# A change to a kernel

A Trainium2 kernel in Tile. Each change is traced through the code before it is run; then its result is given, and at the end why.

## The inputs

From the reference program:

~~~python
D_MODEL = 1024
BATCH = 1
SEQ = 512
DEPTH = 2
DA_HEADS = 4
DA_HEAD_DIM = 64
DA_V_DIM = 2 * DA_HEAD_DIM
DA_QK = 2 * DA_HEADS * DA_HEAD_DIM
DA_WIDTH = DA_HEADS * DA_V_DIM
DIL_GROUPS = ((128, 1), (512, 4), (2048, 16))
DB_HEADS = 8
DB_HEAD_DIM = 64
DB_WIDTH = DB_HEADS * DB_HEAD_DIM
N_BRANCH = 2
FFN_HIDDEN = -(-8 * D_MODEL // (3 * 256)) * 256
ROPE_THETA = 10000.0
Q_BLOCK = 128
NORM_EPS = 1e-6
SUBLN_EPS = 1e-5
NEG_INF = -1e30
IN_SIZES = [DA_QK, DA_QK, DA_WIDTH] + [DB_WIDTH] * (3 * len(DIL_GROUPS)) + [N_BRANCH * D_MODEL]
IN_COLS = sum(IN_SIZES)
kernel_name = "hybrid_diffattn_dilated_swiglu_encoder"
_drawn_inputs = setup_inputs
def setup_inputs(seed: int = 0) -> dict:
    key = jax.random.key(seed)
    ks = jax.random.split(key, 14)
    f32 = jnp.float32
    def nrm(k, shape, scale):
        return jax.random.normal(k, shape, f32) * scale
    def gain(k, shape):
        return 1.0 + 0.05 * jax.random.normal(k, shape, f32)
    return {
        "x": jax.random.normal(ks[0], (BATCH, SEQ, D_MODEL), f32),
        "w_in": nrm(ks[1], (DEPTH, D_MODEL, IN_COLS), D_MODEL ** -0.5),
        "w_a": nrm(ks[2], (DEPTH, DA_WIDTH, D_MODEL), DA_WIDTH ** -0.5),
        "w_b": nrm(ks[3], (DEPTH, DB_WIDTH, D_MODEL), DB_WIDTH ** -0.5),
        "w_out": nrm(ks[4], (DEPTH, D_MODEL, D_MODEL), D_MODEL ** -0.5),
        "lam": nrm(ks[5], (DEPTH, 4, DA_HEAD_DIM), 0.1),
        "subln_g": gain(ks[6], (DEPTH, DA_V_DIM)),
        "norm_mix_pre": gain(ks[7], (DEPTH, D_MODEL)),
        "norm_mix_post": gain(ks[8], (DEPTH, D_MODEL)),
        "w_gate_up": nrm(ks[9], (DEPTH, D_MODEL, 2 * FFN_HIDDEN), D_MODEL ** -0.5),
        "w_down": nrm(ks[10], (DEPTH, FFN_HIDDEN, D_MODEL), FFN_HIDDEN ** -0.5),
        "norm_ffn_pre": gain(ks[11], (DEPTH, D_MODEL)),
        "norm_ffn_post": gain(ks[12], (DEPTH, D_MODEL)),
    }
def setup_inputs(seed=0):
    import zlib
    import numpy as np
    out = dict(_drawn_inputs(seed))
    spreads = {}
    factors = {}
    for name, (base, spread) in spreads.items():
        noise = np.random.default_rng([zlib.crc32(name.encode()), seed]).standard_normal(out[name].shape)
        drawn = base * np.exp(spread * noise) if base else spread * noise
        out[name] = __import__('jax').numpy.asarray(drawn.astype(out[name].dtype))
    for name, factor in factors.items():
        out[name] = (out[name] * factor).astype(out[name].dtype)
    return out
~~~

## The kernel

This version passes the check below.

~~~python
import math
from collections import deque
from contextlib import ExitStack, nullcontext
import concourse.bass as bass
import concourse.tile as tile
from concourse import mybir
from concourse._compat import with_exitstack
F32 = mybir.dt.float32
F32R = mybir.dt.float32r
AF = mybir.ActivationFunctionType
ALU = mybir.AluOpType
AX = mybir.AxisListType
PSUM = bass.MemoryType.PSUM
DRAM = bass.MemoryType.DRAM
P = 128
D = 1024
S = 512
SPLIT_PRI = 400
DELAY = (1, 3, 1, 1, 2)
KT = D // P
NT = S // P
HID = 2816
NH = HID // P
DH = 64
NORM_EPS = 1e-6
SUBLN_EPS = 1e-5
WIN_START = (0, 64, 192, 256)
@with_exitstack
def encoder_trunk_kernel(
    ctx: ExitStack,
    tc: tile.TileContext,
    x, w_in, w_a, w_b, w_out, lam, subln_g, norm_mix_pre, norm_mix_post,
    w_gate_up, w_down, norm_ffn_pre, norm_ffn_post,
    cos_t, sin_t, mask1, mask23, ident_d,
    out,
):
    nc = tc.nc
    depth = w_in.shape[0]
    pp = ctx.enter_context(tc.tile_pool(name="pp", bufs=1))
    ps = ctx.enter_context(tc.tile_pool(name="ps", bufs=4, space=PSUM))
    dp = ctx.enter_context(tc.tile_pool(name="dp", bufs=1, space=DRAM))
    cnt = [0]
    def nm(s):
        cnt[0] += 1
        return f"{s}_{cnt[0]}"
    def pj(shape=(P, S)):
        return ps.tile(list(shape), F32, tag="pj", name=nm("pj"), bufs=3)
    def at(i, shape=(P, S)):
        return ps.tile(list(shape), F32, tag=f"at{i}", name=nm("at"), bufs=1)
    def m4(shape, dt=F32):
        return pp.tile(list(shape), dt, tag="m4", name=nm("m4"), bufs=8)
    def small(n):
        return pp.tile([P, n], F32, tag=f"sm{n}", name=nm("sm"), bufs=8)
    ident = pp.tile([P, P], F32, tag="ident", name="ident")
    mhalf = pp.tile([P, 8], F32, tag="mhalf", name="mhalf")
    nc.vector.memset(mhalf, -0.5)
    def rstd_of(ss, n, scale, eps):
        t = small(n)
        nc.vector.tensor_scalar(out=t, in0=ss, scalar1=scale, scalar2=eps, op0=ALU.mult, op1=ALU.add)
        r = small(n)
        nc.gpsimd.tensor_tensor(out=r, in0=t, in1=mhalf[:, 0:n], op=ALU.pow)
        return r
    def bcast_row(row, n):
        t = m4([P, n])
        nc.sync.dma_start(out=t, in_=row.unsqueeze(0).to_broadcast([P, n]))
        return t
    def load_raw(srcs):
        raw = pp.tile([P, 2048], F32, tag="raw", name=nm("raw"), bufs=2)
        o = 0
        for s in srcs:
            k, c = s.shape[1], s.shape[2]
            nc.sync.dma_start(out=raw[:, o:o + k * c].rearrange("p (k c) -> p k c", k=k), in_=s)
            o += k * c
        return raw
    def split_part(raw, mode, i, scale=None):
        src = {
            "rope": lambda: raw.rearrange("p (g two j) -> p two g j", two=2, j=32)[:, i],
            "cols": lambda: raw.rearrange("p (k two c) -> p two k c", two=2, c=P)[:, i],
            "half": lambda: raw[:, i * 1024:(i + 1) * 1024],
        }[mode]()
        hi = pp.tile([P, 1024], F32R, tag="wh", name=nm("whi"), bufs=8)
        lo = pp.tile([P, 1024], F32R, tag="wh", name=nm("wlo"), bufs=8)
        w = {"rope": 32, "cols": P, "half": 1024}[mode]
        def shp(t):
            return t if mode == "half" else t.rearrange("p (g j) -> p g j", j=w)
        if scale is None:
            nc.scalar.copy(out=shp(hi), in_=src)
            nc.vector.tensor_tensor(out=shp(lo), in0=src, in1=shp(hi.bitcast(F32)), op=ALU.subtract)
        else:
            nc.scalar.activation(out=shp(hi), in_=src, func=AF.Copy, scale=scale)
            nc.vector.scalar_tensor_tensor(out=shp(lo), in0=src, scalar=scale, in1=shp(hi.bitcast(F32)),
                                           op0=ALU.mult, op1=ALU.subtract)
        return hi, lo
    def split(raw, mode, scale=None, pri=SPLIT_PRI):
        with (tc.high_priority(offset=pri) if pri else nullcontext()):
            return [split_part(raw, mode, i, scale) for i in range(2)]
    def mm3(o, pairs, lo=0, hi=None):
        n = len(pairs)
        for i, (ah, al, bh, bl) in list(enumerate(pairs))[lo:hi]:
            nc.tensor.matmul(o, ah, bh, start=(i == 0), stop=False)
            nc.tensor.matmul(o, ah, bl, start=False, stop=False)
            nc.tensor.matmul(o, al, bh, start=False, stop=(i == n - 1))
    class Stream:
        def __init__(self, specs):
            self.specs, self.raws, self.ready = iter(specs), deque(), deque()
        def load(self):
            spec = next(self.specs, None)
            if spec is not None:
                self.raws.append((spec, load_raw(spec[0])))
        def cut(self):
            if not self.raws:
                self.load()
            if not self.raws:
                return
            (_, mode, scale, held), raw = self.raws.popleft()
            self.load()
            if held is None:
                self.ready.append(split(raw, mode, scale))
                return
            res = []
            for kk in range(2):
                hi, lo = held()
                rk = raw[:, kk * D:(kk + 1) * D]
                nc.scalar.copy(out=hi, in_=rk)
                nc.vector.tensor_tensor(out=lo, in0=rk, in1=hi.bitcast(F32), op=ALU.subtract)
                res.append((hi, lo))
            self.ready.append(res)
        def get(self):
            while len(self.ready) < 2 and (self.raws or not self.ready):
                n = len(self.ready)
                self.cut()
                if len(self.ready) == n:
                    break
            return self.ready.popleft()
    attq = []
    clock = [0]
    def att_push(gen, delay, alone=False):
        attq.append([gen, clock[0] + delay, alone])
    def att_step():
        clock[0] += 1
        done = []
        for job in attq:
            if clock[0] < job[1] or (job[2] and job is not attq[0]):
                break
            try:
                draining = next(job[0])
            except StopIteration:
                done.append(job)
                draining = True
            if not draining:
                break
        for job in done:
            attq.remove(job)
    def drive(gen):
        while True:
            try:
                next(gen)
            except StopIteration as done:
                return done.value
            att_step()
    def ws_gen(lhs, rhs, o2=None):
        o2 = [pj(), pj()] if o2 is None else o2
        nk = len(rhs)
        for i in range(2):
            pairs = [lhs(i, k) + rhs[k] for k in range(nk)]
            for h in range(0, nk, 4):
                mm3(o2[i], pairs, h, h + 4)
                yield
        return o2
    def wcols(l, w, c0, n=256):
        return w[l].rearrange("(k p) c -> p k c", p=P)[:, :, c0:c0 + n]
    def ws_halves(jobs, tok_halves, between={}):
        step = S // tok_halves
        outs = [[pj(), pj()], [pj(), at(0)]]
        made = {}
        for hf in range(tok_halves):
            sl = slice(hf * step, (hf + 1) * step)
            for jn, (o2, job) in enumerate(zip(outs, jobs)):
                lhs, rhs = made[jn] = made.get(jn) or job()
                for i in range(2):
                    mm3(o2[i][:, sl], [lhs(i, k) + (rh[:, sl], rl[:, sl]) for k, (rh, rl) in enumerate(rhs)])
                if (hf, jn) in between:
                    between[hf, jn]()
        return outs
    def lhs_cols(w):
        return lambda i, k: tuple(t[:, k * P:(k + 1) * P] for t in w[i])
    def lhs_wide(w):
        return lambda i, k: tuple(t[:, k * 256 + i * P: k * 256 + (i + 1) * P] for t in w)
    def class_rows(t, n):
        return t.rearrange("(t s r) c -> r s t c", s=4, r=4)[n]
    def rows_in(xt, src, n, permuted):
        if permuted:
            for s in range(4):
                nc.sync.dma_start(out=xt[32 * s:32 * s + 32, :], in_=class_rows(src, n)[s])
        else:
            nc.sync.dma_start(out=xt, in_=src[n * P:(n + 1) * P, :])
    def prenorm_scale(xt, t, g):
        ss = small(1)
        nc.scalar.activation(out=t, in_=xt, func=AF.Square, accum_out=ss)
        r = rstd_of(ss, 1, 1.0 / D, NORM_EPS)
        nc.vector.scalar_tensor_tensor(out=t, in0=xt, scalar=r, in1=g, op0=ALU.mult, op1=ALU.mult)
    def prenorm_turn(n, t, hTh, hTl):
        for j in range(2):
            tp = pj((P, 4, P)) if 2 * n + j < 3 else at(2 * n + j - 3, (P, 4, P))
            for q in range(4):
                nc.tensor.transpose(tp[:, q, :], t[:, (4 * j + q) * P:(4 * j + q + 1) * P], ident)
            hv = hTh[:, 4 * j:4 * j + 4, n * P:(n + 1) * P]
            nc.scalar.copy(out=hv, in_=tp)
            nc.vector.tensor_tensor(out=hTl[:, 4 * j:4 * j + 4, n * P:(n + 1) * P], in0=tp,
                                    in1=hv.bitcast(F32), op=ALU.subtract)
    def postnorm_tile(n, pe, src, g, dst, src_perm, dst_perm):
        xt = m4([P, D])
        rows_in(xt, src, n, src_perm)
        t = m4([P, D])
        ss2 = small(2)
        for e in range(2):
            sl = slice(e * S, (e + 1) * S)
            nc.scalar.activation(out=junk, in_=pe[e], func=AF.Square, accum_out=ss2[:, e:e + 1])
            nc.vector.tensor_tensor(out=t[:, sl], in0=pe[e], in1=g[:, sl], op=ALU.mult)
        ss = small(1)
        nc.vector.tensor_tensor(out=ss, in0=ss2[:, 0:1], in1=ss2[:, 1:2], op=ALU.add)
        r = rstd_of(ss, 1, 1.0 / D, NORM_EPS)
        nc.vector.scalar_tensor_tensor(out=xt, in0=t, scalar=r, in1=xt, op0=ALU.mult, op1=ALU.add)
        if dst_perm:
            for s in range(4):
                nc.sync.dma_start(out=class_rows(dst, n)[s], in_=xt[32 * s:32 * s + 32, :])
        else:
            nc.sync.dma_start(out=dst[n * P:(n + 1) * P, :], in_=xt)
        return xt, t
    def new_hT():
        hTh = pp.tile([P, KT, S], F32R, tag="hTh", name=nm("hTh"))
        hTl = pp.tile([P, KT, S], F32R, tag="hTl", name=nm("hTl"))
        return hTh, hTl
    def act_stationary(nk, lhs, post, turn, next_jobs):
        accs = [[pj(), pj()], [pj(), at(0)], [at(1), at(2)], [at(3), at(4)]]
        nch = nk // 2
        held = []
        def step(n, e, k, hi, lo):
            ah, al = lhs(k, n)
            sl = slice(e * S, (e + 1) * S)
            o = accs[n][e]
            nc.tensor.matmul(o, ah, hi[:, sl], start=(k == 0), stop=False)
            nc.tensor.matmul(o, al, hi[:, sl], start=False, stop=False)
            nc.tensor.matmul(o, ah, lo[:, sl], start=False, stop=(k == nk - 1))
        for c in range(nch):
            ks = [(2 * c + kk,) + w for kk, w in enumerate(stream.get())]
            if c >= nch - 2:
                held += ks
                continue
            for kk in ks:
                for n in range(NT):
                    for e in range(2):
                        step(n, e, *kk)
        for n in range(NT):
            for e in range(2):
                for kk in held:
                    step(n, e, *kk)
                if turn is not None and e == 0 and n >= 2:
                    turn(n - 2)
            post(n, accs[n])
        if turn is None:
            return None
        return ws_halves(next_jobs, 2, {(0, 0): lambda: turn(2), (0, 1): lambda: turn(3)})
    def hT_pairs(hT):
        return [(hT[0][:, k, :], hT[1][:, k, :]) for k in range(KT)]
    xs = [dp.tile([S, D], F32, tag=f"xs{i}", name=f"xs{i}") for i in range(2)]
    x0 = x[0]
    yo = out[0]
    big_alloc, act_alloc = [None], [None]
    GB = 3 * 512
    ZC = GB + 3 * 1536
    def specs():
        def win(l, c0, mode, sc=None):
            return [wcols(l, w_in, c0)], mode, sc, None
        def qkv(l, cq, ck, cv):
            return [win(l, cq, "rope", 0.125), win(l, ck, "rope"), win(l, cv, "half")]
        def rows(w, nk, alloc):
            wk = w.rearrange("(k p) c -> p k c", p=P)
            return [([wk[:, 2 * c:2 * c + 2, :]], "half", None, (lambda: alloc[0]()) if c == nk // 2 - 2 else None)
                    for c in range(nk // 2)]
        for l in range(depth):
            for u in range(2):
                yield from qkv(l, 256 * u, 512 + 256 * u, 1024 + 256 * u)[(1 if l == 0 and u == 0 else 0):]
            for u in range(2):
                for gi in range(3):
                    b = GB + gi * 1536 + 256 * u
                    q, k, v = qkv(l, b, b + 512, b + 1024)
                    yield from (k, v, q) if gi == 0 else (q, k, v)
            def gates(c):
                return [win(l, ZC + 256 * c, "cols"), win(l, ZC + D + 256 * c, "cols")]
            def branches(c):
                return [([wcols(l, w_a, 256 * c), wcols(l, w_b, 256 * c)], "half", None, None)]
            yield from gates(0) + gates(1) + branches(0) + branches(1)
            for c in (2, 3):
                yield from gates(c) + branches(c)
            yield from rows(w_out[l], KT, big_alloc)
            for c in range(HID // 256):
                for off in (0, HID):
                    yield [wcols(l, w_gate_up, off + 256 * c)], "cols", None, None
            yield from rows(w_down[l], NH, act_alloc)
    stream = Stream(specs())
    ctx.enter_context(tc.manual_schedule(engines={mybir.EngineType.PE}))
    junk = pp.tile([P, S], mybir.dt.bfloat16, tag="junk", name="junk")
    warm = small(1)
    nc.scalar.activation(out=warm, in_=mhalf[:, 0:1], func=AF.Exp)
    hT = new_hT()
    xt0 = []
    first_raw = []
    for n in range(NT):
        xt0.append(m4([P, D]))
        rows_in(xt0[n], x0, n, True)
        if n == 0:
            g = bcast_row(norm_mix_pre[0], D)
            nc.sync.dma_start(out=ident, in_=ident_d)
        if n == 1:
            first_raw.append(load_raw([wcols(0, w_in, 0)]))
    first_w = []
    ts0 = [m4([P, D]) for n in range(NT)]
    with tc.manual_schedule(engines={mybir.EngineType.Activation, mybir.EngineType.DVE}):
        prenorm_scale(xt0[0], ts0[0], g)
        prenorm_scale(xt0[1], ts0[1], g)
        prenorm_turn(0, ts0[0], *hT)
        first_w.append(split_part(first_raw[0], "rope", 0, 0.125))
        prenorm_turn(1, ts0[1], *hT)
        first_w.append(split_part(first_raw[0], "rope", 1, 0.125))
        prenorm_scale(xt0[2], ts0[2], g)
        prenorm_scale(xt0[3], ts0[3], g)
    hrhs = hT_pairs(hT)
    first = ws_halves([lambda: (lhs_cols(first_w), hrhs), lambda: (lhs_cols(stream.get()), hrhs)], 2,
                      {(0, 0): lambda: prenorm_turn(2, ts0[2], *hT), (0, 1): lambda: prenorm_turn(3, ts0[3], *hT)})
    for l in range(depth):
        lam_init = 0.8 - 0.6 * math.exp(-0.3 * l)
        hTh, hTl = hT
        hrhs = hT_pairs(hT)
        mid = ExitStack()
        ap = mid.enter_context(tc.tile_pool(name=f"ap{l}", bufs=1))
        inner = ExitStack()
        ip = inner.enter_context(tc.tile_pool(name=f"ip{l}", bufs=1))
        cosb = ip.tile([P, S], F32, tag="cos", name=nm("cos"))
        sinb = ip.tile([P, S], F32, tag="sin", name=nm("sin"))
        def rt():
            return ip.tile([P, 2, S], F32, tag="r", name=nm("r"), bufs=3)
        def op(dt=F32R):
            return ip.tile([P, 2, S], dt, tag="op", name=nm("op"), bufs=9)
        def et(shape=(P, S), dt=F32):
            return ip.tile(list(shape), dt, tag="e", name=nm("e"), bufs=8)
        def rope(o2, natural, pair):
            tmp = rt()
            for dst, src in ((pair, (0, 1)), (tmp, (1, 0))):
                tb = cosb if dst is pair else sinb
                for i in range(2):
                    u = o2[src[i]]
                    if natural:
                        nc.vector.tensor_tensor(out=dst[:, i].rearrange("p (t s r) -> p r s t", s=4, r=4),
                                                in0=u.rearrange("p (r s t) -> p r s t", r=4, s=4),
                                                in1=tb.rearrange("p (r s t) -> p r s t", r=4, s=4), op=ALU.mult)
                    else:
                        nc.vector.tensor_tensor(out=dst[:, i], in0=u, in1=tb, op=ALU.mult)
            nc.gpsimd.tensor_tensor(out=pair[:, 0], in0=pair[:, 0], in1=tmp[:, 0], op=ALU.subtract)
            nc.gpsimd.tensor_tensor(out=pair[:, 1], in0=pair[:, 1], in1=tmp[:, 1], op=ALU.add)
            return pair
        def move(dst, src):
            nc.sync.dma_start(out=dst.bitcast(F32) if dst.dtype == F32R else dst,
                              in_=src.bitcast(F32) if src.dtype == F32R else src)
        def big(shape=(P, 4, S), dt=F32R):
            return ap.tile(list(shape), dt, tag="big", name=nm("big"), bufs=4)
        oaT = [big() for i in range(2)]
        def proj_qk(which, first):
            if first is None:
                return (yield from ws_gen(lhs_cols(stream.get()), hrhs))
            if which == 0:
                nc.sync.dma_start(out=cosb, in_=cos_t)
                nc.sync.dma_start(out=sinb, in_=sin_t)
            return first[which]
        def proj_v():
            w2 = stream.get()
            v = m4([P, NT, 256])
            for n2 in range(2):
                o = pj((P, 2, 256))
                for i in range(2):
                    ns = slice((2 * n2 + i) * P, (2 * n2 + i + 1) * P)
                    mm3(o[:, i, :], [(hTh[:, k, ns], hTl[:, k, ns]) +
                                     tuple(t[:, (k % 4) * 256:(k % 4 + 1) * 256] for t in w2[k // 4])
                                     for k in range(KT)])
                    yield
                nc.scalar.copy(out=v[:, 2 * n2:2 * n2 + 2, :], in_=o)
            return v
        def split_of(which, natural, first=None):
            pair = rope((yield from proj_qk(which, first)), natural, rt())
            hi, lo = op(), op()
            nc.scalar.copy(out=hi, in_=pair)
            nc.vector.tensor_tensor(out=lo, in0=pair, in1=hi.bitcast(F32), op=ALU.subtract)
            return hi, lo
        def qk_scores(parts, qs, ks):
            n = len(parts)
            for j, (q, k) in enumerate(parts):
                for half in range(2):
                    for c in range(4):
                        r = slice(32 * c, 32 * c + 32)
                        yield c, q[r, half, qs], k[r, half, ks], j + half == 0, j + half == n
        def parts_of(q, k):
            return [(q[0], k[0]), (q[0], k[1]), (q[1], k[0])]
        def da_proj(first):
            q = yield from split_of(0, False, first)
            k = yield from split_of(1, False, first)
            return parts_of(q, k), (yield from proj_v())
        def da_attn(u, qk, v):
            st = [dict() for _ in range(NT)]
            def scores(n):
                o = [at(c) for c in range(4)]
                for c, q, k, first, last in qk_scores(qk, slice(n * P, (n + 1) * P), slice(0, S)):
                    nc.tensor.matmul(o[c], q, k, start=first, stop=last)
                st[n].update(a=[], r=[])
                for h in range(2):
                    nmx, den, es = small(2), small(2), []
                    for c in range(2):
                        oc = o[2 * h + c]
                        nc.vector.tensor_reduce(out=nmx[:, c:c + 1], in_=oc, axis=AX.X, op=ALU.max, negate=True)
                        e = et()
                        nc.scalar.activation(out=e, in_=oc, func=AF.Exp, bias=nmx[:, c:c + 1],
                                             accum_out=den[:, c:c + 1])
                        es.append(e)
                    r = small(2)
                    nc.vector.reciprocal(out=r, in_=den)
                    nl = small(1)
                    nc.vector.scalar_tensor_tensor(out=nl, in0=den[:, 0:1], scalar=neglam, in1=r[:, 1:2],
                                                   op0=ALU.mult, op1=ALU.mult)
                    nc.vector.scalar_tensor_tensor(out=es[0], in0=es[1], scalar=nl, in1=es[0],
                                                   op0=ALU.mult, op1=ALU.add)
                    st[n]["a"].append(es[0])
                    st[n]["r"].append(r)
            def turn(n):
                st[n]["aT"] = []
                for h in range(2):
                    tp = at(h, (P, 4, P))
                    for kt in range(4):
                        nc.tensor.transpose(tp[:, kt, :], st[n]["a"][h][:, kt * P:(kt + 1) * P], ident)
                    aT = et((P, 4, P))
                    nc.scalar.copy(out=aT, in_=tp)
                    st[n]["aT"].append(aT)
            def values(n):
                oo = st[n]["o"] = at(4, (P, 4, P))
                for h in range(2):
                    for kt in range(4):
                        nc.tensor.matmul(oo[:, h, :], st[n]["aT"][h][:, kt, :], v[:, kt, h * P:(h + 1) * P],
                                         start=(kt == 0), stop=(kt == 3))
                on = et((P, 2, P))
                ss = small(2)
                rr = st[n]["r"]
                for g in range(2):
                    nc.scalar.activation(out=on[:, g, :], in_=oo[:, g, :], func=AF.Square, scale=rr[g][:, 0:1],
                                         accum_out=ss[:, g:g + 1])
                rs = rstd_of(ss, 2, 1.0 / P, SUBLN_EPS)
                for g in range(2):
                    nc.vector.tensor_tensor(out=rs[:, g:g + 1], in0=rs[:, g:g + 1], in1=rr[g][:, 0:1], op=ALU.mult)
                    nc.vector.scalar_tensor_tensor(out=on[:, g, :], in0=oo[:, g, :], scalar=rs[:, g:g + 1], in1=sg,
                                                   op0=ALU.mult, op1=ALU.mult)
                st[n]["on"] = on
            def finish(n):
                tp = st[n]["o"][:, 2:4, :]
                for g in range(2):
                    nc.tensor.transpose(tp[:, g, :], st[n]["on"][:, g, :], ident)
                qs = slice(n * P, (n + 1) * P)
                hv = oaT[0][:, 2 * u:2 * u + 2, qs]
                nc.scalar.copy(out=hv, in_=tp)
                nc.vector.tensor_tensor(out=oaT[1][:, 2 * u:2 * u + 2, qs], in0=tp, in1=hv.bitcast(F32),
                                        op=ALU.subtract)
            yield from pipeline(NT, 4, ((turn, 3), (finish, 7), (values, 5), (scores, 0)))
        def pipeline(n, period, stages):
            for j in range((n - 1) * period + max(lag for _, lag in stages) + 1):
                for f, lag in stages:
                    i, r = divmod(j - lag, period)
                    if r == 0 and 0 <= i < n:
                        f(i)
                yield j >= n * period
        def g_proj(gi):
            if gi == 0:
                k = yield from split_of(1, True)
                v = yield from proj_v()
                vd = dp.tile([S, 256], F32, tag="vd", name=nm("vd"), bufs=2)
                for s in range(4):
                    move(vd.rearrange("(t s r) c -> s t r c", s=4, r=4)[s], v[32 * s:32 * s + 32])
                vn = m4([P, NT, 256])
                move(vn, vd.rearrange("(n p) c -> p n c", p=P))
                vs = m4([P, 3, 256])
                move(vs, vd[64:448].rearrange("(n p) c -> p n c", p=P))
                q = yield from split_of(0, True)
                return parts_of(q, k), vn, vs
            q = rope((yield from proj_qk(0, None)), False, op(F32))
            k = rope((yield from proj_qk(1, None)), False, op(F32))
            return [(q, k)], (yield from proj_v()), None
        def g_attn(gi, qk, v, vs, res):
            og, sts = g_out(gi)
            nb = 2 if gi == 0 else 4
            w = S // nb
            st = [dict() for _ in range(NT // nb)]
            def scores(b):
                o = [at(h, (P, nb, w)) for h in range(4)]
                for i in range(nb):
                    n = b * nb + i
                    k0 = WIN_START[n] if gi == 0 else n * P
                    for h, q, k, first, last in qk_scores(qk, slice(n * P, (n + 1) * P), slice(k0, k0 + w)):
                        nc.tensor.matmul(o[h][:, i, :], q, k, start=first, stop=last)
                st[b]["e"] = []
                for h in range(4):
                    e = et((P, nb, w))
                    if gi == 0:
                        mask = mk1[:, b:b + 2, :]
                    else:
                        mask = mk23[:, gi - 1, :].unsqueeze(1).to_broadcast([P, nb, P])
                    nc.vector.tensor_tensor(out=e, in0=o[h], in1=mask, op=ALU.add)
                    ns = slice(b * nb, (b + 1) * nb)
                    nc.vector.tensor_reduce(out=sts[:, ns, h], in_=e, axis=AX.X, op=ALU.max, negate=True)
                    for i in range(nb):
                        n = b * nb + i
                        nc.scalar.activation(out=e[:, i, :], in_=e[:, i, :], func=AF.Exp, bias=sts[:, n, h:h + 1],
                                             accum_out=sts[:, n, 4 + h:5 + h])
                    st[b]["e"].append(e.rearrange("p b w -> p (b w)"))
            def turn(b):
                st[b]["pt"] = []
                for h in range(4):
                    ev = st[b]["e"][h]
                    pt = et((P, 4, P))
                    if gi == 2:
                        nc.vector.transpose(out=pt.rearrange("p b w -> p (b w)"), in_=ev)
                    else:
                        tp = at(h, (P, 4, P))
                        for i in range(4):
                            nc.tensor.transpose(tp[:, i, :], ev[:, i * P:(i + 1) * P], ident)
                        nc.vector.tensor_copy(out=pt, in_=tp)
                    st[b]["pt"].append(pt)
            def values(b, part):
                o = at(4, (P, 2, 256))
                for i in range(2 * part, 2 * part + 2):
                    n = b * nb + i
                    cols = slice((n % 2) * P, (n % 2 + 1) * P)
                    for pr in range(2):
                        for kt in range(2 if gi == 0 else 1):
                            for hh in range(2):
                                h = 2 * pr + hh
                                hs = slice(h * DH, (h + 1) * DH)
                                pt = st[b]["pt"][h]
                                if gi == 0:
                                    s = WIN_START[n] + kt * P
                                    vt = v[:, s // P, hs] if s % P == 0 else vs[:, s // P, hs]
                                    nc.tensor.matmul(o[hh * DH:(hh + 1) * DH, pr, cols], vt, pt[:, 2 * i + kt, :],
                                                     start=(kt == 0), stop=(kt == 1))
                                else:
                                    nc.tensor.matmul(o[hh * DH:(hh + 1) * DH, pr, cols], v[:, n, hs], pt[:, i, :],
                                                     start=True, stop=True)
                if gi == 0:
                    for pr in range(2):
                        nc.scalar.copy(out=og[:, pr, :].rearrange("p (r s t) -> p t s r", r=4, s=4)[:, 16 * b:16 * b + 16],
                                       in_=o[:, pr, :].rearrange("p (t s r) -> p t s r", s=4, r=4))
                else:
                    nc.scalar.copy(out=og[:, :, 256 * part:256 * part + 256], in_=o)
            parts = [((lambda b, part=part: values(b, part)), 5 + part) for part in range(nb // 2)]
            yield from pipeline(NT // nb, 4, (*parts, (turn, 3), (scores, 0)))
            res.append((og, to_class(sts) if gi == 0 else sts))
        def gst():
            return pp.tile([P, NT, 8], F32, tag="gst", name=nm("gst"), bufs=4)
        def g_out(gi):
            return m4([P, 2, S]), gst()
        def to_class(st):
            scs = dp.tile([S, 8], F32, tag="scs", name=nm("scs"), bufs=2)
            move(scs.rearrange("(n p) c -> p n c", p=P), st)
            sc = gst()
            for s in range(4):
                move(sc[32 * s:32 * s + 32], scs.rearrange("(t s r) c -> s t r c", s=4, r=4)[s])
            return sc
        def combine(u, res):
            os_, sts = zip(*res)
            mn = pp.tile([P, NT, 4], F32, tag="cmn", name=nm("cmn"), bufs=1)
            nc.vector.tensor_tensor(out=mn, in0=sts[0][:, :, 0:4], in1=sts[1][:, :, 0:4], op=ALU.min)
            nc.vector.tensor_tensor(out=mn, in0=mn, in1=sts[2][:, :, 0:4], op=ALU.min)
            eg = pp.tile([P, 3, NT, 4], F32, tag="ceg", name=nm("ceg"), bufs=1)
            dg = pp.tile([P, 3, NT, 4], F32, tag="cdg", name=nm("cdg"), bufs=1)
            for i in range(3):
                nc.vector.tensor_tensor(out=eg[:, i], in0=mn, in1=sts[i][:, :, 0:4], op=ALU.subtract)
            nc.scalar.activation(out=eg, in_=eg, func=AF.Exp)
            for i in range(3):
                nc.vector.tensor_tensor(out=dg[:, i], in0=eg[:, i], in1=sts[i][:, :, 4:8], op=ALU.mult)
            nc.vector.tensor_tensor(out=mn, in0=dg[:, 0], in1=dg[:, 1], op=ALU.add)
            nc.vector.tensor_tensor(out=mn, in0=mn, in1=dg[:, 2], op=ALU.add)
            nc.vector.reciprocal(out=mn, in_=mn)
            for i in range(3):
                nc.vector.tensor_tensor(out=eg[:, i], in0=eg[:, i], in1=mn, op=ALU.mult)
            wb = {}
            for i in range(3):
                for pr in range(2):
                    wb[i, pr] = et((P, NT, P))
                    nc.scalar.copy(out=wb[i, pr].rearrange("p n (h d) -> p n h d", d=DH),
                                   in_=eg[:, i, :, 2 * pr:2 * pr + 2].unsqueeze(3).to_broadcast([P, NT, 2, DH]))
            for _ in range(3):
                yield True
            for i in range(3):
                for pr in range(2):
                    tp = at(3 + pr, (P, NT, P))
                    for n in range(NT):
                        nc.tensor.transpose(tp[:, n, :], wb[i, pr][:, n, :], ident)
                    ov = os_[i][:, pr, :]
                    nc.vector.tensor_tensor(out=ov, in0=ov, in1=tp.rearrange("p n q -> p (n q)"), op=ALU.mult)
                yield True
            nc.gpsimd.tensor_tensor(out=os_[0], in0=os_[0], in1=os_[1], op=ALU.add)
            nc.vector.tensor_tensor(out=os_[0], in0=os_[0], in1=os_[2], op=ALU.add)
            hv = obT[0][:, 2 * u:2 * u + 2, :]
            nc.scalar.copy(out=hv, in_=os_[0])
            nc.vector.tensor_tensor(out=obT[1][:, 2 * u:2 * u + 2, :], in0=os_[0], in1=hv.bitcast(F32), op=ALU.subtract)
        for u in range(2):
            st_ = drive(da_proj(first if u == 0 else None))
            if u == 0:
                lamt = et((P, 4, DH))
                nc.sync.dma_start(out=lamt.rearrange("p a b -> p (a b)"),
                                  in_=lam[l].rearrange("a b -> (a b)").unsqueeze(0).to_broadcast([P, 4 * DH]))
                lprod = et((P, 2, DH))
                lv = lamt.rearrange("p (a two) d -> p a two d", two=2)
                nc.vector.tensor_tensor(out=lprod, in0=lv[:, :, 0], in1=lv[:, :, 1], op=ALU.mult)
                lsum = small(2)
                nc.vector.tensor_reduce(out=lsum, in_=lprod, axis=AX.X, op=ALU.add)
                lexp = small(2)
                nc.scalar.activation(out=lexp, in_=lsum, func=AF.Exp)
                neglam = ip.tile([P, 1], F32, tag="neglam", name=nm("neglam"))
                nc.vector.tensor_tensor(out=neglam, in0=lexp[:, 1:2], in1=lexp[:, 0:1], op=ALU.subtract)
                nc.vector.tensor_scalar(out=neglam, in0=neglam, scalar1=-lam_init, scalar2=None, op0=ALU.add)
                sg = ip.tile([P, P], F32, tag="sg", name=nm("sg"))
                nc.sync.dma_start(out=sg, in_=subln_g[l].unsqueeze(0).to_broadcast([P, P]))
                nc.vector.tensor_scalar(out=sg, in0=sg, scalar1=1.0 - lam_init, scalar2=None, op0=ALU.mult)
                mk1 = ip.tile([P, 3, 256], F32, tag="mk1", name=nm("mk1"))
                nc.sync.dma_start(out=mk1, in_=mask1)
                mk23 = ip.tile([P, 2, P], F32, tag="mk23", name=nm("mk23"))
                nc.sync.dma_start(out=mk23, in_=mask23)
            att_push(da_attn(u, *st_), DELAY[0] + (DELAY[4] if u == 0 else 0))
        obT = [big() for i in range(2)]
        for u in range(2):
            res = []
            for gi in range(3):
                att_push(g_attn(gi, *drive(g_proj(gi)), res), DELAY[1 + gi])
            att_push(combine(u, res), 0, True)
        def gate(early):
            zs = []
            for br in range(2):
                o2 = yield from ws_gen(lhs_cols(stream.get()), hrhs)
                z = m4([P, 2, S])
                for i in range(2):
                    if early:
                        nc.scalar.copy(out=z[:, i, :], in_=o2[i])
                    else:
                        nc.scalar.activation(out=z[:, i, :], in_=o2[i], func=AF.Sigmoid)
                zs.append(z)
            return zs
        z01 = [drive(gate(True)), drive(gate(True))]
        while attq:
            att_step()
        inner.close()
        gp = mid.enter_context(tc.tile_pool(name=f"gp{l}", bufs=1))
        mg = [gp.tile([P, KT, S], F32R, tag=f"mg{i}", name=nm("mg")) for i in range(2)]
        def late_w():
            return gp.tile([P, D], F32R, tag="lw", name=nm("lw"), bufs=4)
        big_alloc[0] = lambda: (late_w(), late_w())
        def branch(c, zs, early):
            if early:
                for z in zs:
                    nc.scalar.activation(out=z, in_=z, func=AF.Sigmoid)
            w2 = stream.get()
            for br, oT in enumerate((oaT, obT)):
                rhs = [(oT[0][:, k, :], oT[1][:, k, :]) for k in range(4)]
                o2 = drive(ws_gen(lhs_wide(w2[br]), rhs))
                for i in range(2):
                    nc.vector.tensor_tensor(out=zs[br][:, i, :], in0=zs[br][:, i, :], in1=o2[i], op=ALU.mult)
            nc.gpsimd.tensor_tensor(out=zs[0], in0=zs[0], in1=zs[1], op=ALU.add)
            hv = mg[0][:, 2 * c:2 * c + 2, :]
            nc.scalar.copy(out=hv, in_=zs[0])
            nc.vector.tensor_tensor(out=mg[1][:, 2 * c:2 * c + 2, :], in0=zs[0], in1=hv.bitcast(F32), op=ALU.subtract)
        branch(0, z01[0], True)
        branch(1, z01[1], True)
        for c in (2, 3):
            branch(c, drive(gate(False)), False)
        gpost = bcast_row(norm_mix_post[l], D)
        gpre = bcast_row(norm_ffn_pre[l], D)
        hT = new_hT()
        src = x0 if l == 0 else xs[1]
        ts = {}
        def post_mix(n, pe):
            xt, ts[n] = postnorm_tile(n, pe, src, gpost, xs[0], l == 0, False)
            prenorm_scale(xt, ts[n], gpre)
        job = lambda: (lhs_cols(stream.get()), hT_pairs(hT))
        first = act_stationary(KT, lambda k, n: (mg[0][:, k, n * P:(n + 1) * P], mg[1][:, k, n * P:(n + 1) * P]),
                               post_mix, lambda n: prenorm_turn(n, ts[n], *hT), [job, job])
        mid.close()
        fs = ExitStack()
        fp = fs.enter_context(tc.tile_pool(name=f"fp{l}", bufs=1))
        def act_tile():
            return fp.tile([P, 2 * S], F32R, tag="ac", name=nm("ac"), bufs=NH)
        ac = []
        for c in range(HID // 256):
            if c == 0:
                og_, ou_ = first
            else:
                og_, ou_ = [drive(ws_gen(lhs_cols(stream.get()), hT_pairs(hT))) for _ in range(2)]
            ac.append((act_tile(), act_tile()))
            for i in range(2):
                s = fp.tile([P, S], F32, tag="s", name=nm("s"), bufs=2)
                nc.scalar.activation(out=s, in_=og_[i], func=AF.Silu)
                nc.vector.tensor_tensor(out=s, in0=s, in1=ou_[i], op=ALU.mult)
                hv = ac[c][0][:, i * S:(i + 1) * S]
                nc.scalar.copy(out=hv, in_=s)
                nc.vector.tensor_tensor(out=ac[c][1][:, i * S:(i + 1) * S], in0=s, in1=hv.bitcast(F32), op=ALU.subtract)
        gpost = bcast_row(norm_ffn_post[l], D)
        last = l == depth - 1
        if not last:
            gpre = bcast_row(norm_mix_pre[l + 1], D)
        def act_lhs(k, n):
            o = (k % 2) * S + n * P
            return ac[k // 2][0][:, o:o + P], ac[k // 2][1][:, o:o + P]
        def post_ffn(n, pe):
            xt, ts[n] = postnorm_tile(n, pe, xs[0], gpost, yo if last else xs[1], False, last)
            if not last:
                prenorm_scale(xt, ts[n], gpre)
        act_alloc[0] = lambda: (act_tile(), act_tile())
        if not last:
            hT = new_hT()
            hT_next = hT
        job = lambda: (lhs_cols(stream.get()), hT_pairs(hT_next))
        first = act_stationary(NH, act_lhs, post_ffn, None if last else lambda n: prenorm_turn(n, ts[n], *hT_next),
                               [job, job])
        fs.close()
_INS = ["x", "w_in", "w_a", "w_b", "w_out", "lam", "subln_g", "norm_mix_pre", "norm_mix_post",
        "w_gate_up", "w_down", "norm_ffn_pre", "norm_ffn_post"]
_OUTS = [((1, S, D), "float32")]
def _constants():
    import numpy as np
    e = np.arange(0, DH, 2, dtype=np.float32) / np.float32(DH)
    inv = np.float32(1.0) / (10000.0 ** e.astype(np.float64)).astype(np.float32)
    pos = np.arange(S).reshape(32, 4, 4).transpose(2, 1, 0).reshape(-1).astype(np.float32)
    ang = pos[:, None] * inv[None, :]
    cos = np.ascontiguousarray(np.tile(np.cos(ang).T, (4, 1)).astype(np.float32))
    sin = np.ascontiguousarray(np.tile(np.sin(ang).T, (4, 1)).astype(np.float32))
    neg = np.float32(-1e30)
    i = np.arange(P)[:, None]
    j = np.arange(256)[None, :]
    m1 = np.stack([np.where(np.abs(P * n + i - (WIN_START[n] + j)) <= 64, np.float32(0), neg) for n in (0, 1, 3)], 1)
    t = np.arange(P).reshape(32, 4).T.reshape(-1)
    dt = t[:, None] - t[None, :]
    m23 = np.stack([np.where(np.abs(dt) <= 64, np.float32(0), neg), np.where(dt % 4 == 0, np.float32(0), neg)], 1)
    return {"cos": cos, "sin": sin, "mask1": np.ascontiguousarray(m1.astype(np.float32)),
            "mask23": np.ascontiguousarray(m23.astype(np.float32)), "ident": np.eye(P, dtype=np.float32)}
def kernel(**inputs):
    import numpy as _np
    import concourse.bacc as _bacc
    import concourse.tile as _tile
    from concourse import mybir as _mybir
    from concourse.bass_utils import run_bass_kernel_spmd as _run
    nc = _bacc.Bacc("TRN2", target_bir_lowering=False, num_devices=1, dynamic_dma_scratch_size=4096)
    arrays, args = {}, []
    named = [(n, inputs[n]) for n in _INS] + list(_constants().items())
    for name, value in named:
        a = _np.ascontiguousarray(value)
        arrays[f"in_{name}_dram"] = a
        args.append(nc.dram_tensor(f"in_{name}_dram", a.shape, _mybir.dt.from_np(a.dtype), kind="ExternalInput").ap())
    for i, (shape, dtype) in enumerate(_OUTS):
        dt = _mybir.dt.from_np(_np.dtype(dtype))
        args.append(nc.dram_tensor(f"out_{i}_dram", shape, dt, kind="ExternalOutput").ap())
    with _tile.TileContext(nc) as tc:
        encoder_trunk_kernel(tc, *args)
    r = _run(nc, [arrays], core_ids=[0])
    return r.results[0]["out_0_dram"]
~~~

## The check

Each version is built for the chip and then run in the instruction-level simulator with its race detector on. The run must end, and the outputs must be finite and agree with the reference within bounds. A version can fail by a data race, a semaphore race, a deadlock, NaN or inf, wrong values, a read of memory that it has not written, or a refusal by the build. The simulator fills memory that was never written with NaN and refuses most reads of bytes that still belong to an earlier tile. Tile gives a tile its slot at its first write; tiles of one tag take their slots in the order in which the code first writes them, while other ready work may be reordered; a deadlock over slots is found when the kernel is built.

## Change 1, to the kernel above

~~~diff
--- before.py
+++ after.py
@@ -235,13 +235,15 @@
         accs = [[pj(), pj()], [pj(), at(0)], [at(1), at(2)], [at(3), at(4)]]
         nch = nk // 2
         held = []
-        def step(n, e, k, hi, lo):
+        def step(n, k, hi, lo):
             ah, al = lhs(k, n)
-            sl = slice(e * S, (e + 1) * S)
-            o = accs[n][e]
-            nc.tensor.matmul(o, ah, hi[:, sl], start=(k == 0), stop=False)
-            nc.tensor.matmul(o, al, hi[:, sl], start=False, stop=False)
-            nc.tensor.matmul(o, ah, lo[:, sl], start=False, stop=(k == nk - 1))
+            for j, (a, w) in enumerate(((ah, hi), (al, hi), (ah, lo))):
+                for r in range(2):
+                    for g in range(2):
+                        e = (g + r) % 2
+                        rows = slice(64 * g, 64 * g + 64)
+                        nc.tensor.matmul(accs[n][e], a[rows], w[rows, e * S:(e + 1) * S],
+                                         start=(k + j + r == 0), stop=(k == nk - 1 and j + r == 3))
         for c in range(nch):
             ks = [(2 * c + kk,) + w for kk, w in enumerate(stream.get())]
             if c >= nch - 2:
@@ -249,13 +251,11 @@
                 continue
             for kk in ks:
                 for n in range(NT):
-                    for e in range(2):
-                        step(n, e, *kk)
+                    step(n, *kk)
         for n in range(NT):
-            for e in range(2):
-                for kk in held:
-                    step(n, e, *kk)
-                if turn is not None and e == 0 and n >= 2:
+            for i, kk in enumerate(held):
+                step(n, *kk)
+                if turn is not None and 2 * i + 2 == len(held) and n >= 2:
                     turn(n - 2)
             post(n, accs[n])
         if turn is None:
~~~

### Trace

1. Hunks in order.
   - Hunk 1 rewrites `step` in `act_stationary`. It loses argument `e`. Each 128-row matmul becomes two 64-row ones, on `a[rows]` and `w[rows, e * S:(e + 1) * S]` with `rows = slice(64 * g, 64 * g + 64)`. The outputs are still the whole banks `accs[n][0]` and `accs[n][1]`. `start` and `stop` are recomputed.
   - Hunk 2 drops the `e` loop for the early chunks.
   - Hunk 3 drops the `e` loop for the held chunks. It moves `turn(n - 2)` to after the held index `i` with `2 * i + 2 == len(held)`.
   - No pool, tag, buffer count or explicit semaphore changes.

2. Matmul order inside one `step`, for a fixed `j`.
   - r=0, g=0: e=0, rows 0-63. Call this M1, into bank A = `accs[n][0]`.
   - r=0, g=1: e=1, rows 64-127. M2, into bank B = `accs[n][1]`.
   - r=1, g=0: e=1, rows 0-63. M3, into bank B.
   - r=1, g=1: e=0, rows 64-127. M4, into bank A.
   - The next `j` starts again with M1 into bank A. One step is 12 matmuls, against 6 before over both values of `e`.

3. Is the sum complete? For each `j`, bank A gets rows 0-63 (M1) and rows 64-127 (M4), and bank B gets rows 64-127 (M2) and rows 0-63 (M3). The three pairs (ah,hi), (al,hi), (ah,lo) are the three of the old code. All 128 contraction rows appear once per term per bank, so the values agree up to fp32 summation order.

4. Are the flags right? `start=(k + j + r == 0)` is true only for k=0, j=0, r=0, that is M1 on A and M2 on B. Those are the first write of each bank, and the output covers 128 partitions and 512 columns. M3 and M4 have r=1 and accumulate. For a middle trip, k=3 has no start and no stop. `stop` needs k == nk-1 and j + r == 3, so j=2, r=1: M3 closes B and M4 closes A, each the last write of its bank. With nk=8, `nch`=4, chunks 2 and 3 are held, and k runs 4,5,6,7 in `held`; the last is 7 = nk-1. With nk=22, `nch`=11 and `held` is k=18..21. Flags close correctly.

5. Are the operands legal? `a` is a [128,128] view of `mg` or `ac`, and `a[rows]` is [64,128] starting at partition 0 or 64. `w` is a [128,1024] F32R tile, and the slice is [64,512] at the same start partition. The output is 512 fp32, one bank. The Trainium skill's tensor engine page gives the row tile position from where lhsT and rhs start, at 0/32/64/96, so 64 is allowed and both operands agree. The passing `qk_scores` already issues row-sliced F32R matmuls. Nothing is refused on these lines.

6. Does the moved `turn` deadlock or overwrite live data? `len(held)` is 4 in both calls, so `2 * i + 2 == 4` fires at i=1, once per n, for n=2 and n=3.
   - `turn(0)` takes two `pj` slots, those of `accs[0]`, freed by `post(0)`, which was traced earlier.
   - `turn(1)` takes `pj` (2 < 3), the slot of `accs[1][0]`, and `at(0)`, the slot of `accs[1][1]`, freed by `post(1)`.
   - The n=2 and n=3 accumulators sit on `at(1)`..`at(4)`, so the transposes open no group in those banks. `post(0)` and `post(1)` need only matmuls already issued on PE. There is no cycle, and first-write order inside each tag is as before.

7. Is the order between row tiles safe? M1 and M2 use different 64-row groups, and the tensor engine page states that tiles at different row positions run concurrently, starting about 4 ns apart. M1 and M2 go to different banks, so that pair is the intended overlap.

   The next pair is M2 (rows 64-127, bank B) and M3 (rows 0-63, bank B). M3 needs only row group 0, which M1 leaves before M2 leaves row group 1. So M3 can begin streaming into bank B while M2's last columns are still being written to bank B. Both cover all four quadrants.

   The same holds for M4 (rows 64-127, bank A) and the following M1 (rows 0-63, bank A).

8. Does anything separate M2 from M3? Could PE program order do so? Starting and completing in order does not forbid overlap: each may start after and end after the other and still both be writing. The Trainium skill's PSUM page says that different row tiles cannot access one bank at the same time, that software must synchronise them, and that on trn2 two row tiles in one bank × quadrant raise the collision error.

   Does Tile insert a wait? Two TensorE instructions on one tile get queue order only, which does not suffice across row tiles; the advice is a separate PSUM tile per row tile. The diff adds no wait, and `accs[n][e]` is one tile written by both row tiles.

9. Comparison with the row tiling that passes. In `qk_scores`, row group `c` writes only `o[c]`, with `o = [at(c) for c in range(4)]` or one `at(h)` per head, so each row tile owns its bank. The changed `step` swaps banks between row tiles at r=1. The rotation keeps M1 and M2 apart but leaves M2 and M3 adjacent in B. The suspicion stands.

10. Remaining places. `post` reads `pe[e]` after the last writes of both banks; Tile orders ACT and DVE behind those matmuls. Next comes the reuse of `pj` slots by `ws_halves`: its matmuls are full 128-row, and the slots carry release waits. No SBUF size changes.

11. Weighing. Values, flags, operands and slot order all close. What remains is that two row tiles write one PSUM bank back to back with nothing between them but queue order. It occurs in the first `step` (layer 0, `w_out`, k=0, n=0, between M2 and M3) and then in every step. The forecast is a PSUM bank conflict between row tiles, reported as a data race. The residual chance of passing rests on the detector treating PE queue order as sufficient.

Verdict before the run: it fails with a data race (chance of passing: 12 in 100).

### Result

The version failed with a data race.

~~~text
PsumBankConflict: PSUM bank conflict (core 0): PE WRITE(pj_768_4950) and the earlier PE WRITE(pj_768_4950) both use PSUM bank 1, partitions 0-31, and nothing orders them: the earlier instruction is PE instruction #3170 and engine PE is only synchronized with PE instructions through #3156. PSUM collision: two Tensor Engine matmuls from different row tiles (stationary operands at SBUF partitions 64 and 0, tiling mode 64x128) write the same PSUM bank quadrant (partitions 0-127 and 0-127) without ordering. The PE array runs different row tiles of one tiling mode concurrently; on trn2 this is NRT error 1004 (PSUM_COLLISION) at 4 or more fp32 columns per matmul and silently wrong sums at 1-2 columns.
Prior Instruction I-4968 :  PE Matmult wait:S[DVE_49]>=455 out=[dt.float32@pj_768_4950_set:[[512, 128], [1, 512]]] in=[dt.float32r@whi_755_4876_set+66048:[[1024, 64], [1, 512]], dt.float32r@mg_693_4407_set+262144:[[4096, 64], [1, 128]]] start_tensor_calc=True stop_tensor_calc=False tile_size=(64, 128) tile_position=(64, 0) 
Current Instruction I-4969 :  PE Matmult out=[dt.float32@pj_768_4950_set:[[512, 128], [1, 512]]] in=[dt.float32r@whi_755_4876_set+512:[[1024, 64], [1, 512]], dt.float32r@mg_693_4407_set:[[4096, 64], [1, 128]]] start_tensor_calc=False stop_tensor_calc=False tile_size=(64, 128) tile_position=(0, 0) 
~~~

## Trying a fix

Steps 7 and 8 found it. Instruction #3170 is M2 (row tile 64, `accs[0][1]`); I-4969 is M3 (row tile 0), same bank 1, with PE synchronized only through #3156. A repair that keeps the row tiles must order every row-tile swap, by a completed semaphore wait or an explicit drain; no spare banks exist for separate sums.

~~~diff
--- before.py
+++ after.py
@@ -238,11 +238,13 @@
         def step(n, k, hi, lo):
             ah, al = lhs(k, n)
-            for j, (a, w) in enumerate(((ah, hi), (al, hi), (ah, lo))):
-                for r in range(2):
+            for i, r in enumerate((k % 2, 1 - k % 2)):
+                if i:
+                    nc.vector.tensor_copy(out=junk[:, 0:1], in_=accs[n][r][:, 0:1])
+                for j, (a, w) in enumerate(((ah, hi), (al, hi), (ah, lo))):
                     for g in range(2):
                         e = (g + r) % 2
                         rows = slice(64 * g, 64 * g + 64)
                         nc.tensor.matmul(accs[n][e], a[rows], w[rows, e * S:(e + 1) * S],
-                                         start=(k + j + r == 0), stop=(k == nk - 1 and j + r == 3))
+                                         start=(k + j + i == 0), stop=(k == nk - 1 and j + i == 3))
         for c in range(nch):
             ks = [(2 * c + kk,) + w for kk, w in enumerate(stream.get())]
~~~

Each bank keeps one row tile for three terms. Before the swap, VectorE reads the bank written last; Tile makes that read wait for its matmul and the next matmul wait for the read. Alternating order by `k` parity removes swaps between steps on one bank. Flags still open and close each bank once. The main risk is a refusal of the read inside an open accumulation group; `junk` adds only ordinary waits and no space. Chance of passing: 85 in 100.

The patched version stopped with an error in the simulator.

~~~text
RuntimeError: Attempt to read from psum tensor pj_768_4950 but that data is in the middle of an accumulation group. 
~~~

### A second try, on top of the first

The run stops before it can judge the ordering: the first try read `accs[n][r]` at the swap, and `pj_768_4950` had no `stop` yet, so its patch fell short. The first cause stands. In `step`, with k=0, bank `accs[0][1]` takes three matmuls from row tile 64, and the VectorE read comes before the three from row tile 0; the group is closed only at k = nk - 1. Every such swap lies inside an open group, so no partial sum may be read there. A repair can wait on the matmul's completion without touching PSUM. The moving tile `lo` can supply that: a write to it must wait for the matmul that read it, and the next matmul must wait for that write, provided the second half starts with `lo`.

~~~diff
--- before.py
+++ after.py
@@ -240,6 +240,7 @@
             for i, r in enumerate((k % 2, 1 - k % 2)):
                 if i:
-                    nc.vector.tensor_copy(out=junk[:, 0:1], in_=accs[n][r][:, 0:1])
-                for j, (a, w) in enumerate(((ah, hi), (al, hi), (ah, lo))):
+                    edge = lo[:, r * S:r * S + 1]
+                    nc.vector.tensor_copy(out=edge, in_=edge.bitcast(F32))
+                for j, (a, w) in enumerate(((ah, hi), (al, hi), (ah, lo))[::1 - 2 * i]):
                     for g in range(2):
                         e = (g + r) % 2
~~~

The copy rewrites one column of `lo` with its own already rounded values. The last matmul of the first half read that column in rows 64-127, and the first of the second half reads it in rows 0-63, so Tile orders matmul, copy, matmul. PSUM is not read. Reversing the terms keeps the sum, and position still sets the flags. The risk is in the in-place copy or extra waits; slots and space are unchanged. Chance of passing: 85 in 100.

The patched version passed the check.

The patch cures the fault the check names: row tiles still split `step`, and each swap now waits for a completed matmul. It gives up overlap across the swap and the bank exchange at each `j`, and it adds one VectorE copy per step. "no partial sum may be read there" holds for the simulator only; the PSUM page allows a synchronised read on hardware. The patched version was not run on a chip.

## Why change 1 failed

The deciding rule is on the Trainium skill's PSUM page: different row tiles must not write one bank at the same time, and software must order them. Before the change every matmul of `step` spanned all 128 rows, so one row tile wrote each bank. A run on a chip would meet the fault too: at 512 columns the message and the page give error 1004. The first try met a second rule, the simulator's: PSUM data that it holds to be in the middle of an accumulation group, still without its `stop`, cannot be read.

The trace in hindsight. The forecast was right, and by the true cause. Step 7 decided it, step 8 correctly refused queue order as protection, and step 11 placed the fault at k=0, n=0, which the printed offsets confirm. Step 1 miscounts the hunks: the diff has two, and the loops for the early and the held chunks are both in the second; nothing later rests on it. The result settles the doubt left in step 11: the detector does not accept PE queue order between row tiles. The M4-to-M1 pair in bank A was not reached in the failing version, since the run stopped at the earlier pair. The patched version removes that pair between the terms of a step by keeping one row tile on each bank for three terms, and between steps by alternating the order with `k`. For odd `k`, bank A still goes from row tile 64 to row tile 0 at the swap, where the copy orders the two.

To carry over. When a matmul is split along the contraction into row tiles, list the writers of each PSUM bank: two different row tiles of one tiling mode writing one bank quadrant need more than TensorE queue order, so give each row tile its own PSUM tile, or make the second wait for the first's completion.
